# A change to a kernel

A Trainium2 kernel in raw Bass. Each change is traced through the code before it is run; then its result is given, and at the end why.

## The inputs

From the reference program:

~~~python
D_MODEL = 1024
BATCH = 1
SEQ = 256
DEPTH = 2
DEC_BATCH = 8
DEC_SEQ = 1
PAST_LEN = 1024
PAGE_SIZE = 128
N_HEADS = 8
N_KV_HEADS = 2
GROUP = N_HEADS // N_KV_HEADS
HEAD_DIM = 64
WINDOW = 128
ATTN_BLOCK = 128
ROPE_THETA = 10000.0
DN_HEADS = 4
DN_DK = 128
DN_DV = 128
CONV_W = 4
DN_CHUNK = 64
D_FF = 2816
EPS = 1e-6
ATTN_Q = N_HEADS * HEAD_DIM
ATTN_KV = N_KV_HEADS * HEAD_DIM
DN_QK = DN_HEADS * DN_DK
DN_V = DN_HEADS * DN_DV
CONV_DIM = 2 * DN_QK + DN_V
SPLIT_SIZES = (ATTN_Q, ATTN_KV, ATTN_KV, CONV_DIM, DN_V, DN_HEADS, DN_HEADS, D_MODEL, D_MODEL)
IN_COLS = sum(SPLIT_SIZES)
kernel_name = "hybrid_swa_sink_gated_deltanet_macaron_step"
_drawn_inputs = setup_inputs
def setup_inputs(seed: int = 0) -> dict:
    key = jax.random.key(seed)
    ks = jax.random.split(key, 24)
    nrm = jax.random.normal
    f32 = jnp.float32
    dt = jnp.exp(jax.random.uniform(ks[14], (DEPTH, DN_HEADS), minval=math.log(1e-3), maxval=math.log(1e-1)))
    return {
        "x_prompt": nrm(ks[0], (BATCH, SEQ, D_MODEL), f32),
        "x_sample": nrm(ks[1], (DEC_BATCH, DEC_SEQ, D_MODEL), f32),
        "cache_swa_k": nrm(ks[2], (DEPTH, DEC_BATCH, WINDOW, N_KV_HEADS, HEAD_DIM), f32),
        "cache_swa_v": nrm(ks[3], (DEPTH, DEC_BATCH, WINDOW, N_KV_HEADS, HEAD_DIM), f32),
        "state_dn": 0.05 * nrm(ks[4], (DEPTH, DEC_BATCH, DN_HEADS, DN_DK, DN_DV), f32),
        "state_conv": nrm(ks[5], (DEPTH, DEC_BATCH, CONV_W - 1, CONV_DIM), f32),
        "ffn1_norm": 1.0 + 0.02 * nrm(ks[6], (DEPTH, D_MODEL), f32),
        "ffn1_w_gate_up": nrm(ks[7], (DEPTH, D_MODEL, 2 * D_FF), f32) * D_MODEL ** -0.5,
        "ffn1_w_down": nrm(ks[8], (DEPTH, D_FF, D_MODEL), f32) * D_FF ** -0.5,
        "mix_norm": 1.0 + 0.02 * nrm(ks[9], (DEPTH, D_MODEL), f32),
        "w_in": nrm(ks[10], (DEPTH, D_MODEL, IN_COLS), f32) * D_MODEL ** -0.5,
        "q_norm": 1.0 + 0.02 * nrm(ks[11], (DEPTH, HEAD_DIM), f32),
        "k_norm": 1.0 + 0.02 * nrm(ks[12], (DEPTH, HEAD_DIM), f32),
        "attn_sinks": 0.5 * nrm(ks[13], (DEPTH, N_HEADS), f32),
        "conv_w": nrm(ks[15], (DEPTH, CONV_W, CONV_DIM), f32) * CONV_W ** -0.5,
        "dn_A_log": jnp.log(jax.random.uniform(ks[16], (DEPTH, DN_HEADS), minval=1.0, maxval=16.0)),
        "dn_dt_bias": dt + jnp.log(-jnp.expm1(-dt)),
        "dn_out_norm": 1.0 + 0.02 * nrm(ks[17], (DEPTH, DN_DV), f32),
        "w_attn_o": nrm(ks[18], (DEPTH, ATTN_Q, D_MODEL), f32) * ATTN_Q ** -0.5,
        "w_dn_o": nrm(ks[19], (DEPTH, DN_V, D_MODEL), f32) * DN_V ** -0.5,
        "w_out": nrm(ks[20], (DEPTH, D_MODEL, D_MODEL), f32) * D_MODEL ** -0.5,
        "ffn2_norm": 1.0 + 0.02 * nrm(ks[21], (DEPTH, D_MODEL), f32),
        "ffn2_w_gate_up": nrm(ks[22], (DEPTH, D_MODEL, 2 * D_FF), f32) * D_MODEL ** -0.5,
        "ffn2_w_down": nrm(ks[23], (DEPTH, D_FF, D_MODEL), f32) * D_FF ** -0.5,
    }
def setup_inputs(seed=0):
    import zlib
    import numpy as np
    out = dict(_drawn_inputs(seed))
    spreads = {}
    factors = {'ffn1_norm': 3.927,
     'q_norm': 31.858,
     'k_norm': 8.68,
     'attn_sinks': 56.016,
     'dn_out_norm': 28.328,
     'ffn2_norm': 5.007}
    for name, (base, spread) in spreads.items():
        noise = np.random.default_rng([zlib.crc32(name.encode()), seed]).standard_normal(out[name].shape)
        drawn = base * np.exp(spread * noise) if base else spread * noise
        out[name] = __import__('jax').numpy.asarray(drawn.astype(out[name].dtype))
    for name, factor in factors.items():
        out[name] = (out[name] * factor).astype(out[name].dtype)
    return out
~~~

## The kernel

This version passes the check below. Parts that the changes do not touch are left out, as marked.

~~~python
from contextlib import ExitStack
import numpy as np
import concourse.bass as bass
from concourse import mybir
F32 = mybir.dt.float32
F32R = mybir.dt.float32r
ACT = mybir.ActivationFunctionType
ALU = mybir.AluOpType
AX = mybir.AxisListType
P = 128
DEPTH, D_MODEL, D_FF = 2, 1024, 2816
T, B = 256, 8
N = T + B
PAST_LEN, WINDOW = 1024, 128
N_HEADS, N_KV, HEAD_DIM = 8, 2, 64
GROUP = N_HEADS // N_KV
H, DK, CONV_W = 4, 128, 4
# ... lines 18 to 56 left out
LEV_FIRST, DB = 4, 16
# ... lines 58 to 65 left out
    def __init__(self, sem, per_layer, before=0):
        self.sem, self.per_layer, self.before = sem, per_layer, before
    def at(self, layer, n):
        return layer * self.per_layer + (self.before + n)
class Steps:
    def __init__(self, sem, name, plan):
        self.sem, self.n = sem, 0
# ... lines 73 to 79 left out
    def at(self, layer, *name):
        return layer * max(self.seen.values(), default=1) + self.seen.get(name, 1)
def host_constants():
# ... lines 83 to 88 left out
    half = HEAD_DIM // 2
    for m in range(P):
        k = m + half if m % HEAD_DIM < half else m - half
        c[k, K_PERM + m] = -1.0 if m % HEAD_DIM < half else 1.0
        c[m, K_BLK2 + m // HEAD_DIM] = 1
    pos = np.concatenate([np.arange(T), np.full(B, PAST_LEN)]).astype(np.float32)
    inv = (1.0 / (np.float32(10000.0) ** (np.arange(half, dtype=np.float32) / half))).astype(np.float32)
    ang = pos[None] * inv[i % half][:, None]
# ... lines 97 to 101 left out
        at = K_LEV + 64 * (lv - LEV_FIRST)
# ... lines 103 to 151 left out
def host_params(a):
# ... lines 153 to 163 left out
    cw = a["conv_w"].reshape(DEPTH, CONV_W, 3, H, P)[:, :, [1, 0, 2]]
# ... lines 165 to 172 left out
def build(nc, stream, xT, params, consts, outs, ins, plan):
    ctx = ExitStack()
    with ctx:
# ... lines 176 to 207 left out
        def sig(name, per_layer, before=0):
            return Signal(ctx.enter_context(nc.semaphore(name)), per_layer, before)
        w_loaded = [ctx.enter_context(nc.semaphore(f"w_loaded{r}")) for r in range(RING)]
        w_head = sig("w_head", UNITS)
        w_tail = sig("w_tail", UNITS)
        w_used = sig("w_used", UNITS, 1)
# ... lines 214 to 223 left out
        par_ready = sig("par_ready", 1)
        x_done = sig("x_done", 24, 8)
        xh_done = sig("xh_done", 24, 8)
        xl_done = sig("xl_done", 24, 8)
        sq_done = sig("sq_done", 24, 8)
        acc_done = sig("acc_done", 24, 8)
        ss_ready = sig("ss_ready", 3)
        var_ready = sig("var_ready", 3)
        acc_clear = sig("acc_clear", 3, 1)
        rstd_ready = sig("rstd_ready", 3)
        rsb_ready = sig("rsb_ready", 3)
        rs_ready = sig("rs_ready", 3)
        gate_ready = sig("gate_ready", 2 * FT)
        glu_g = sig("glu_g", 2 * FT)
        glu_t = sig("glu_t", 2 * FT)
        glu_a = sig("glu_a", 2 * FT)
        glu_free = sig("glu_free", 2 * FT, RING)
        glu_h = sig("glu_h", 2 * FT)
        glu_hh = sig("glu_hh", 2 * FT)
        h_ready = sig("h_ready", 2 * FT, RING)
        out_ready = sig("out_ready", 12)
# ... lines 245 to 257 left out
        def split_half(L, u, half):
            mid = used_tiles(u) // 2
            if half:
# ... lines 261 to 293 left out
        def pe_spread(L, n):
            nc.tensor.wait_ge(rstd_ready.sem, rstd_ready.at(L, n + 1))
            for b in range(3):
                mm = nc.tensor.transpose(STAT[:, b * THIRD:(b + 1) * THIRD], rst[0:THIRD, b:b + 1].to_broadcast([THIRD, P]),
# ... lines 298 to 397 left out
        def hh_tile(f):
            return tile_of(hh, f) if isinstance(f, int) else hh[:, bass.ds(f * N, N)]
        def hl_tile(f):
            return tile_of(hl, f) if isinstance(f, int) else hl[:, bass.ds(f * N, N)]
# ... lines 402 to 454 left out
                    split_whole(L, u + 1, (u + 1) % RING)
        def act_down(L, ph):
            u0, e0 = (U_D1, U_D2)[ph], (0, 16)[ph]
            col = (C_MIX, C_N1NEXT)[ph]
            for m in range(KT):
                for u in {0: (0,), 1: (1, 2)}[m % 2]:
                    u += u0 + m // 2 * 3
                    split_head(L, u + AHEAD, (u + AHEAD) % RING, (u + AHEAD) // RING)
                act_operand(L, e0 + m, m, col)
        def steps(name):
            return Steps(ctx.enter_context(nc.semaphore(name)), name, plan)
        gt = place("gt", 16 * N, at=arena)
        z = place("z", H * N, at=arena + 16 * N)
        CW = T + 3 + B
        craw_at = arena + 20 * N
        craw = place("craw", 12 * CW, at=craw_at)
        cv_at = craw_at + -(-12 * CW // 8) * 8
        cv = place("cv", 12 * N, at=cv_at)
        top[0] = max(top[0], -(-(cv_at + 12 * N) // 8) * 8)
        mixh = place("mixh", KT * N, F32R, at=craw_at)
        assert KT * N <= 12 * CW
        mixl_v = place("mixl_v", 4 * N, F32R, at=cv_at + 8 * N)
        mixl_z = place("mixl_z", 4 * N, F32R, at=arena + 16 * N)
        act_scr, sq4, k_scr = gt[:, 0:4 * N], gt[:, 4 * N:8 * N], gt[:, 8 * N:9 * N]
        rope_a, rope_b, z_scr = gt[:, 9 * N:10 * N], gt[:, 10 * N:11 * N], gt[:, 11 * N:15 * N]
        crawv = place("crawv", 4 * CW, at=arena + 11 * N)
        assert 4 * CW <= 5 * N
        aq_at = top[0]
        aq = place("aq", 4 * N)
        oah = place("oah", 4 * N, F32R, at=aq_at)
        oal = place("oal", 4 * N, F32R, at=top[0])
        ak, av = place("ak", N), place("av", N)
        kT = place("kT", N)
        cst = place("cst", 12 * 3 * B)
        assert 3 * N + 12 * 3 * B >= 4 * N
        kc = place("kc", B * P)
        vc = place("vc", B * P)
        st_at = top[0] - 2 * B * P
        states = place("states", 2 * B * P, at=st_at)
        rows1 = place("rows1", 256, F32R, at=top[0])
        ktok, vtok = place("ktok", 3 * P), place("vtok", 3 * P)
        otok_at = top[0]
        otok = place("otok", 2 * 512)
        names = ("K", "T", "U", "Y", "B", "P")
        m0T_at = top[0] + 512
        M = [{n: place("m0" + n, 512) for n in names},
             {n: place("m1" + n, 512, at=craw_at + 512 * i) for i, n in enumerate(names)}]
        sm_at = top[0]
        smx = nc.alloc_sbuf_tensor_at("smx", [P, 4 * 384], F32, offset=base0 + 4 * gbuf_at)
        sm = [smx[:, 384 * i:384 * (i + 1)] for i in range(2)]
        ptb = [smx[:, 384 * (2 + i):384 * (3 + i)] for i in range(2)]
        drows = [place("drow0", B * P, F32R, at=craw_at), place("drow1", B * P, F32R, at=craw_at + 2 * 512),
                 place("drow2", B * P, F32R, at=gbuf_at), place("drow3", B * P, F32R, at=otok_at)]
        assert 2 * B * P <= 8 * N and 8 * N <= 5 * 512
# ... lines 509 to 516 stand in the diff
        ba8 = place("ba8", N)
        bt = place("bt", 24)
        small = place("small", 12 * 12)
        x2, ab, e1, lnv, sp_, g_, bet, th, negA, egx = [small[:, 12 * i:12 * (i + 1)] for i in range(10)]
        eg = place("eg", 24)
        kbs, hbs, rqg, btk = place("kbs", 8), place("hbs", 8), place("rqg", 8), place("btk", 8)
        dx, abc = place("dx", 64), place("abc", 64)
        pa_, pb_ = place("pa_", 96), place("pb_", 96)
        stp, sts = place("stp", 36), place("sts", 96)
        st, rkq = place("st", 80), place("rkq", 80)
        kq2, dgs = place("kq2", 64), place("dgs", 64)
        avar, arst = place("avar", 6), place("arst", 6)
        qvar, rqa = place("qvar", 16), place("rqa", 16)
        svar, srst = place("svar", 1), place("srst", 1)
        mx, nm, den, esk, rec = [place(n, 16) for n in ("mx", "nm", "den", "esk", "rec")]
        sT, sl, pts = place("sT", 64), place("sl", 130), place("pts", 64)
        rmat, pvs, oas = [place(n, 32) for n in ("rmat", "pvs", "oas")]
        prod, qsq = place("prod", 64), place("qsq", 64)
        smax, snm, sden, sesk, srec = [place(n, 1) for n in ("smax", "snm", "sden", "sesk", "srec")]
        oss, ovar, orst = place("oss", 8), place("ovar", 8), place("orst", 8)
        qkp, qkb, dlt, tmp32, osq, osv, osr = [place(n, 32) for n in ("qkp", "qkb", "dlt", "tmp32", "osq", "osv", "osr")]
        rows0 = place("rows0", 256, F32R, at=sq_at)
        kstk, dstk = place("kstk", 96, F32R), place("dstk", 96, F32R)
        assert base0 + 4 * top[0] <= nc.sbuf_usable_end, (top[0], nc.sbuf_usable_end)
        win_ready = sig("win_ready", 19)
        win_free = sig("win_free", 38, 2)
        pe_ba, pe_dn, pe_at, pe_sd = steps("pe_ba"), steps("pe_dn"), steps("pe_at"), steps("pe_sd")
        v_ba, v_conv, v_dn, v_at, v_sd = steps("v_ba"), steps("v_conv"), steps("v_dn"), steps("v_at"), steps("v_sd")
        a_ba, a_conv, a_dn, a_at, a_sd = steps("a_ba"), steps("a_conv"), steps("a_dn"), steps("a_at"), steps("a_sd")
        g_mix = steps("g_mix")
        v_gate, a_gate = steps("v_gate"), steps("a_gate")
        pe_ad, v_ad, a_ad = steps("pe_ad"), steps("v_ad"), steps("a_ad")
        d_cst, d_kc, d_vc = sig("d_cst", 16), sig("d_kc", 16), sig("d_vc", 16)
        d_state = [sig("d_state0", 16), sig("d_state1", 16)]
        d_stout = sig("d_stout", 64)
        d_conv = sig("d_conv", 32)
# ... lines 553 to 560 stand in the diff
        ident, ones = con[:, K_ID:K_ID + P], con[:, K_ONES:K_ONES + P]
        def turn(out, src):
            n = src.shape[0]
            if n == P and src.shape[1] == P:
                return TE.transpose(out, src, ident)
            return TE.matmul(out, src, con[0:n, K_ID:K_ID + n], start=True, stop=True)
        def mixl(m):
            return tile_of(mixl_v, m) if m < 4 else tile_of(mixl_z, m - 4)
        def hd4(t):
            return t.rearrange("p (h d) -> p h d", h=4)
        def hs(t, h):
            return t[:, h * P:(h + 1) * P]
        def cvt(group, h):
            n = {"q": 0, "k": 4, "v": 8}[group] + h
            return cv[:, n * N:(n + 1) * N]
        def craw1(i):
            return craw[:, i * CW:(i + 1) * CW] if i < 8 else crawv[:, (i - 8) * CW:(i - 7) * CW]
        def craw4(g):
            return (craw[:, 4 * g * CW:(4 * g + 4) * CW] if g < 2 else crawv[:, :]).rearrange("p (c w) -> p c w", c=4)
        def at_tile(i):
            return ORDER.index(i) + 1
        LAST_IN_CRAW = 1
        def cv4(group):
            n = {"q": 0, "k": 4, "v": 8}[group]
            return cv[:, n * N:(n + 4) * N].rearrange("p (h t) -> p h t", h=4)
        def bc(ap, n):
            return ap.unsqueeze(2).to_broadcast([ap.shape[0], ap.shape[1], n])
        def bcm(ap, n):
            return ap.unsqueeze(1).to_broadcast([ap.shape[0], n, ap.shape[1]])
        def tok(c):
            return slice(c * P, (c + 1) * P)
        BA_, B7 = banks[6], banks[7]
        CB = [(banks[2], banks[3]), (banks[4], banks[5])]
        def pe_win(L, i, mid):
            u, t0 = U_IN + i // 2, KT * (i % 2)
            if i % 2 == 0:
                wait_unit(L, u)
            TE.wait_ge(win_free.sem, win_free.at(L, i - 1))
            for k in range(KT):
                if k == KT // 2:
                    mid()
                for n in range(k, k + 4 if k % 4 == 0 else k):
                    if i == 8:
                        pe_stats(L, "k", n)
                    if i == 15:
                        pe_stats(L, "q", n)
                    if i == 20:
                        pe_q_stats(L, n)
                    if i == 22:
                        pe_s_scores(L, n)
                if i in (31, 32):
                    pe_pred(L, 0, 8 * (i - 31) + k)
                if i in (34, 35):
                    pe_pred(L, 1, 8 * (i - 34) + k)
# ... lines 615 to 717 left out
        def pool_conv_state(L):
            GE.wait_ge(d_cst.sem, d_cst.at(L, 16))
            GE.wait_ge(par_ready.sem, par_ready.at(L, 1))
            c4 = cst[:, :].rearrange("p (t c b) -> p t c b", t=3, c=12)
            pa, pb = [t[:, :].rearrange("p (c b) -> p c b", c=12) for t in (pa_, pb_)]
            for tap in range(CONV_W - 1):
                GE.tensor_tensor(pb if tap else pa, c4[:, tap], conv_w(0, 12, tap),
                                 ALU.mult).then_inc(g_mix.sem, g_mix.mark("mul", tap))
                if tap:
                    GE.wait_ge(g_mix.sem, g_mix.at(L, "mul", tap))
                    GE.tensor_tensor(pa, pa, pb, ALU.add).then_inc(g_mix.sem, g_mix.mark("add", tap))
                    GE.wait_ge(g_mix.sem, g_mix.at(L, "add", tap))
        def pool_conv(L, g):
            GE.wait_ge(win_free.sem, win_free.at(L, at_tile(4 * g + 3)))
            pa, pb = [t[:, 32 * g:32 * g + 32].rearrange("p (c b) -> p c b", c=4) for t in (pa_, pb_)]
            GE.tensor_tensor(pb, craw4(g)[:, :, T + 3:CW], conv_w(4 * g, 4, 3),
                             ALU.mult).then_inc(g_mix.sem, g_mix.mark("new", g))
            GE.wait_ge(g_mix.sem, g_mix.at(L, "new", g))
            GE.tensor_tensor(cv4(GRP[g])[:, :, T:N], pa, pb, ALU.add).then_inc(g_mix.sem, g_mix.mark("conv", g))
        def act_conv(L, g):
            grp = GRP[g]
            SE.wait_ge(v_conv.sem, v_conv.at(L, "tap3", 4 * g + 3))
            SE.wait_ge(g_mix.sem, g_mix.at(L, "conv", g))
# ... lines 741 to 778 left out
        def pool_stats(L, grp):
            o = {"k": 0, "q": 40}[grp]
            GE.wait_ge(v_dn.sem, v_dn.at(L, "ss", grp))
            GE.tensor_tensor(rkq[:, o:o + 8], st[:, o:o + 8], mhalf[:, 0:8], ALU.pow).then_inc(g_mix.sem, g_mix.mark("rsqrt", grp))
        def pool_stats_sample(L, grp):
            o = {"k": 8, "q": 48}[grp]
            GE.wait_ge(v_dn.sem, v_dn.at(L, "ss sample", grp))
            GE.tensor_tensor(rkq[0:32, o:o + 1], st[0:32, o:o + 1], mhalf[0:32, 0:1],
                             ALU.pow).then_inc(g_mix.sem, g_mix.mark("rsqrt sample", grp))
        def dve_q_factor(L):
            VE.wait_ge(g_mix.sem, g_mix.at(L, "rsqrt", "q"))
# ... lines 790 to 792 left out
        def dve_sample_diag(L):
            for n, grp, o in ((0, "k", 8), (1, "q", 48)):
                VE.wait_ge(g_mix.sem, g_mix.at(L, "rsqrt sample", grp))
# ... lines 796 to 808 left out
        def dve_decay_lhs(L, c):
            for h in range(H):
                VE.tensor_scalar(hs(M[c]["B"], h), con[:, K_LE:K_LE + P], g_[:, 4 * c + h:4 * c + h + 1], None,
                                 ALU.mult).then_inc(v_dn.sem, v_dn.mark("tg", c, h))
        def act_decay_lhs(L, c):
            SE.wait_ge(a_conv.sem, a_conv.at(L, "stage", LAST_IN_CRAW))
            SE.wait_ge(g_mix.sem, g_mix.at(L, "conv", LAST_IN_CRAW))
            SE.wait_ge(v_conv.sem, v_conv.at(L, "tap3", 4 * LAST_IN_CRAW + 3))
            SE.wait_ge(v_ba.sem, v_ba.at(L, "g"))
            for h in range(H):
                SE.activation(hs(M[c]["B"], h), con[:, K_LE:K_LE + P], ACT.Copy,
                              scale=g_[:, 4 * c + h:4 * c + h + 1]).then_inc(a_dn.sem, a_dn.mark("tg", c, h))
        def pe_decay(L, c):
            if c:
                TE.wait_ge(a_dn.sem, a_dn.at(L, "tg", c, 3))
            else:
                TE.wait_ge(v_dn.sem, v_dn.at(L, "tg", c, 3))
            for h in range(H):
                mm = TE.matmul(hs(CB[c][0], h), hs(M[c]["B"], h), con[:, K_GT:K_GT + P], start=True, stop=True)
            mm.then_inc(pe_dn.sem, pe_dn.mark("D", c))
        def act_decay(L, c):
            SE.wait_ge(pe_dn.sem, pe_dn.at(L, "D", c))
            SE.activation(M[c]["P"][:, :], CB[c][0][:, :], ACT.Exp).then_inc(a_dn.sem, a_dn.mark("E", c))
        def dve_decay(L, c):
            VE.wait_ge(a_dn.sem, a_dn.at(L, "E", c))
            VE.tensor_tensor(hd4(M[c]["P"][:, :]), hd4(M[c]["P"][:, :]), bcm(con[:, K_TRIL:K_TRIL + P], 4),
                             ALU.mult).then_inc(v_dn.sem, v_dn.mark("E", c))
        def pe_turn(L, c, src, bank, name, wait):
            TE.wait_ge(wait[0].sem, wait[0].at(L, *wait[1]))
            for h in range(H):
                mm = TE.transpose(hs(bank, h), src(h), ident)
            mm.then_inc(pe_dn.sem, pe_dn.mark(name, c))
        def pe_k_turn(L, c):
            TE.wait_ge(a_dn.sem, a_dn.at(L, "E", c))
            pe_turn(L, c, lambda h: cvt("k", h)[:, tok(c)], CB[c][0], "k tok", (v_conv, ("silu", 0)))
        def act_K(L, c):
            SE.wait_ge(pe_dn.sem, pe_dn.at(L, "k tok", c))
            SE.copy(M[c]["K"][:, :], CB[c][0][:, :]).then_inc(a_dn.sem, a_dn.mark("K", c))
        def dve_k_factor(L):
            VE.wait_ge(g_mix.sem, g_mix.at(L, "rsqrt", "k"))
            VE.scalar_tensor_tensor(out=hbs[:, :], in0=bet[:, 0:8], scalar=0.5, in1=rkq[:, 0:8], op0=ALU.mult,
                                    op1=ALU.mult).then_inc(v_dn.sem, v_dn.mark("hb"))
            VE.wait_ge(v_dn.sem, v_dn.at(L, "hb"))
            VE.scalar_tensor_tensor(out=btk[:, :], in0=hbs[:, :], scalar=2.0, in1=rkq[:, 0:8], op0=ALU.mult,
                                    op1=ALU.mult).then_inc(v_dn.sem, v_dn.mark("btk"))
        def kraw(c, h):
            return cvt("k", h)[:, tok(c)]
        def pe_kk(L, c):
            TE.wait_ge(a_dn.sem, a_dn.at(L, "K", c))
            for h in range(H):
                mm = TE.matmul(hs(CB[c][0], h), kraw(c, h), kraw(c, h), start=True, stop=True)
            mm.then_inc(pe_dn.sem, pe_dn.mark("kk", c))
        def dve_A(L, c):
            VE.wait_ge(pe_dn.sem, pe_dn.at(L, "kk", c))
            VE.wait_ge(v_dn.sem, v_dn.at(L, "E", c))
            VE.wait_ge(v_dn.sem, v_dn.at(L, "btk"))
            for h in range(H):
                VE.scalar_tensor_tensor(out=hs(M[c]["Y"], h), in0=hs(CB[c][0], h), scalar=btk[:, 4 * c + h:4 * c + h + 1],
                                        in1=hs(M[c]["P"], h), op0=ALU.mult, op1=ALU.mult).then_inc(v_dn.sem, v_dn.mark("A", c, h))
        def pe_B(L, c):
            pe_turn(L, c, lambda h: hs(M[c]["Y"], h), CB[c][1], "B", (v_dn, ("A", c, 3)))
# ... lines 870 to 902 stand in the diff
                GE.wait_ge(g_mix.sem, g_mix.at(L, "sub", c, j - 1))
                GE.tensor_tensor(p, bc(a[:, j + 1:DB, j], j + 1), bcm(t[:, j, 0:j + 1], m),
                                 ALU.mult).then_inc(g_mix.sem, g_mix.mark("prod", c, j))
                GE.wait_ge(g_mix.sem, g_mix.at(L, "prod", c, j))
# ... lines 907 to 924 stand in the diff
        def even(t, h, s):
            return hs(t, h).rearrange("p (n two e) -> p n two e", two=2, e=s)[:, :, 0]
        def pe_Y(L, c, lv):
            TE.wait_ge(a_dn.sem, a_dn.at(L, "U", c, lv - 1))
            for h in range(H):
                mm = TE.matmul(CB[c][0][:, 64 * h:64 * h + 64], hs(M[c]["B"], h), even(M[c]["T"], h, 2 ** lv),
                               start=True, stop=True)
            mm.then_inc(pe_dn.sem, pe_dn.mark("Y", c, lv))
        def dve_Y(L, c, lv):
            VE.wait_ge(pe_dn.sem, pe_dn.at(L, "Y", c, lv))
            VE.tensor_tensor(hd4(M[c]["Y"][:, 0:256]), hd4(CB[c][0][:, 0:256]),
                             bcm(con[:, K_LEV + 64 * (lv - LEV_FIRST):K_LEV + 64 * (lv - LEV_FIRST) + 64], 4),
                             ALU.mult).then_inc(v_dn.sem, v_dn.mark("Y", c, lv))
        def pe_Z(L, c, lv):
            TE.wait_ge(v_dn.sem, v_dn.at(L, "Y", c, lv))
            TE.wait_ge(a_dn.sem, a_dn.at(L, "U", c, lv - 1))
            for h in range(H):
                if lv == 6:
                    mm = TE.matmul(CB[c][1][0:64, 64 * h:64 * h + 64], M[c]["Y"][:, 64 * h:64 * h + 64],
                                   hs(M[c]["U"], h)[:, 64:128], start=True, stop=True)
                else:
                    mm = TE.matmul(CB[c][1][:, 64 * h:64 * h + 64], hs(M[c]["U"], h), M[c]["Y"][:, 64 * h:64 * h + 64],
                                   start=True, stop=True)
            mm.then_inc(pe_dn.sem, pe_dn.mark("Z", c, lv))
        def dve_Z(L, c, lv):
            VE.wait_ge(pe_dn.sem, pe_dn.at(L, "Z", c, lv))
            if lv == 6:
                t = hd4(M[c]["U"][0:64, :])[:, :, 64:128]
                VE.tensor_tensor(t, t, hd4(CB[c][1][0:64, 0:256]), ALU.subtract).then_inc(v_dn.sem, v_dn.mark("T", c, lv))
                return
            s = 2 ** lv
            t = M[c]["T"][:, :].rearrange("p (n two e) -> p n two e", two=2, e=s)[:, :, 0]
            VE.tensor_tensor(t, t, CB[c][1][:, 0:256].rearrange("p (n e) -> p n e", e=s),
                             ALU.subtract).then_inc(v_dn.sem, v_dn.mark("T", c, lv))
        def pe_U(L, c, lv):
            pe_turn(L, c, lambda h: hs(M[c]["T"], h), CB[c][0], f"U{lv}", (v_dn, ("T", c, lv)))
        def act_U(L, c, lv):
            SE.wait_ge(pe_dn.sem, pe_dn.at(L, f"U{lv}", c))
            SE.copy(M[c]["U"][:, :], CB[c][0][:, :]).then_inc(a_dn.sem, a_dn.mark("U", c, lv))
        QKB = BA_
        def pe_qk_product(L, c):
            TE.wait_ge(v_conv.sem, v_conv.at(L, "silu", 1))
            if c:
                TE.wait_ge(a_dn.sem, a_dn.at(L, "PT", 0))
            else:
                TE.wait_ge(a_at.sem, a_at.at(L, "vtok"))
            for h in range(H):
                mm = TE.matmul(hs(QKB, h), cvt("q", h)[:, tok(c)], kraw(c, h), start=True, stop=True)
            mm.then_inc(pe_dn.sem, pe_dn.mark("qk", c))
        def dve_qk(L, c):
            VE.wait_ge(pe_dn.sem, pe_dn.at(L, "qk", c))
            VE.wait_ge(v_dn.sem, v_dn.at(L, "rq"))
            for h in range(H):
                VE.scalar_tensor_tensor(out=hs(M[c]["P"], h), in0=hs(QKB, h), scalar=rkq[:, 40 + 4 * c + h:41 + 4 * c + h],
                                        in1=hs(M[c]["P"], h), op0=ALU.mult, op1=ALU.mult).then_inc(v_dn.sem, v_dn.mark("P", c, h))
# ... lines 980 to 983 left out
            SE.copy(M[c]["P"][:, :], QKB[:, :]).then_inc(a_dn.sem, a_dn.mark("PT", c))
        def pe_v_turn(L, c):
            TE.wait_ge(v_dn.sem, v_dn.at(L, "T", c, 6))
            pe_turn(L, c, lambda h: cvt("v", h)[:, tok(c)], CB[c][1], "v tok", (v_conv, ("silu", 2)))
        def dve_bV(L, c):
            VE.wait_ge(pe_dn.sem, pe_dn.at(L, "v tok", c))
            VE.wait_ge(a_dn.sem, a_dn.at(L, "K", c))
            VE.tensor_tensor(hd4(M[c]["B"][:, :]), hd4(CB[c][1][:, :]), bc(hbs[:, 4 * c:4 * c + 4], P),
                             ALU.mult).then_inc(v_dn.sem, v_dn.mark("bV", c))
            if c:
                VE.wait_ge(pe_dn.sem, pe_dn.at(L, "Z", c, 6))
                VE.tensor_tensor(hd4(M[c]["T"][:, :]), hd4(M[c]["K"][:, :]), bc(kbs[:, 4 * c:4 * c + 4], P),
                                 ALU.mult).then_inc(v_dn.sem, v_dn.mark("Kb"))
            VE.tensor_tensor(hd4(M[c]["Y"][:, :]), hd4(M[c]["K"][:, :]), bc(eg[:, 8 + 4 * c:12 + 4 * c], P),
                             ALU.mult).then_inc(v_dn.sem, v_dn.mark("Kdec", c))
        def pe_u0(L):
            TE.wait_ge(v_dn.sem, v_dn.at(L, "Kdec", 1))
            TE.wait_ge(v_dn.sem, v_dn.at(L, "T", 0, 6))
            TE.wait_ge(v_dn.sem, v_dn.at(L, "T", 1, 6))
            for h in range(H):
                mm = TE.matmul(hs(CB[0][0], h), hs(M[0]["U"], h), hs(M[0]["B"], h), start=True, stop=True)
            mm.then_inc(pe_dn.sem, pe_dn.mark("u0"))
            for h in range(H):
# ... lines 1007 to 1012 left out
            SE.activation(M[0]["T"][:, :], CB[1][1][:, :], ACT.Copy, scale=-1.0).then_inc(a_dn.sem, a_dn.mark("wT"))
        def pe_S1(L):
            TE.wait_ge(a_dn.sem, a_dn.at(L, "u0"))
            for h in range(H):
                mm = TE.matmul(hs(CB[0][0], h), hs(M[0]["Y"], h), hs(M[0]["K"], h), start=True, stop=True)
            mm.then_inc(pe_dn.sem, pe_dn.mark("S1"))
            for h in range(H):
# ... lines 1020 to 1027 left out
        def pe_u1(L):
            TE.wait_ge(a_dn.sem, a_dn.at(L, "S1"))
            for h in range(H):
# ... lines 1031 to 1033 left out
            for h in range(H):
# ... lines 1035 to 1039 left out
        def dve_qS(L):
            VE.wait_ge(pe_dn.sem, pe_dn.at(L, "qS"))
            VE.tensor_tensor(hd4(M[0]["P"][:, :]), hd4(CB[1][1][:, :]), bc(rqg[:, 4:8], P),
                             ALU.mult).then_inc(v_dn.sem, v_dn.mark("qS"))
        def pe_o1(L):
            TE.wait_ge(a_dn.sem, a_dn.at(L, "u1"))
            TE.wait_ge(v_dn.sem, v_dn.at(L, "o", 0))
            for h in range(H):
                mm = TE.matmul(hs(CB[0][1], h), hs(M[1]["P"], h), hs(M[1]["K"], h), start=True, stop=True)
            mm.then_inc(pe_dn.sem, pe_dn.mark("o1"))
            for h in range(H):
                mm = TE.matmul(hs(CB[0][0], h), hs(M[1]["Y"], h), hs(M[1]["K"], h), start=True, stop=True)
            mm.then_inc(pe_dn.sem, pe_dn.mark("S2"))
        def dve_o1(L):
# ... lines 1054 to 1057 left out
            for h in range(H):
                VE.scalar_tensor_tensor(out=hs(M[0]["K"], h), in0=hs(M[0]["U"], h), scalar=eg[:, 20 + h:21 + h],
                                        in1=hs(CB[0][0], h), op0=ALU.mult, op1=ALU.add).then_inc(v_dn.sem, v_dn.mark("S2", h))
        def act_onorm(L, c):
            SE.wait_ge(v_dn.sem, v_dn.at(L, "o", c))
            for h in range(H):
                SE.activation(hs(M[0][("T", "Y")[c]], h), hs(M[c]["B"], h), ACT.Square,
# ... lines 1065 to 1068 left out
        def pool_onorm(L):
            GE.wait_ge(v_dn.sem, v_dn.at(L, "ovar"))
            GE.tensor_tensor(orst[:, :], ovar[:, :], mhalf[:, 0:8], ALU.pow).then_inc(g_mix.sem, g_mix.mark("orst"))
        def dve_oscale(L):
            VE.wait_ge(g_mix.sem, g_mix.at(L, "orst"))
            for c in range(2):
                VE.tensor_tensor(hd4(M[c]["B"][:, :]), hd4(M[c]["B"][:, :]), bc(orst[:, 4 * c:4 * c + 4], P),
                                 ALU.mult).then_inc(v_dn.sem, v_dn.mark("on", c))
# ... lines 1077 to 1082 left out
        def dve_oT(L, c):
# ... lines 1084 to 1087 left out
            VE.tensor_tensor(z4[:, :, tok(c)], hd4(CB[1][c][:, :]), z4[:, :, tok(c)],
# ... lines 1089 to 1135 left out
        def pool_k(L):
            GE.wait_ge(v_at.sem, v_at.at(L, "kvar"))
            GE.tensor_tensor(arst[:, :], avar[:, :], mhalf[:, 0:6], ALU.pow).then_inc(g_mix.sem, g_mix.mark("k rsqrt"))
# ... lines 1139 to 1144 left out
        def dve_k_norm(L):
            VE.wait_ge(pe_at.sem, pe_at.at(L, "k tok"))
            VE.wait_ge(g_mix.sem, g_mix.at(L, "k rsqrt"))
# ... lines 1148 to 1192 left out
        def dve_q_sq(L):
            VE.wait_ge(a_at.sem, a_at.at(L, "q sq", 3))
            for kv in range(2):
                half = slice(64 * kv, 64 * kv + 64)
                VE.tensor_copy(qsq[half, 32 * kv:32 * kv + 32].rearrange("p (t b) -> p t b", t=4),
                               sq4.rearrange("p (h t) -> p h t", h=4)[half, :, T:N]).then_inc(v_at.sem, v_at.mark("q sq", kv))
# ... lines 1199 to 1209 left out
        def dve_q_stats(L):
# ... lines 1211 to 1214 left out
            for kv in range(2):
                half = slice(64 * kv, 64 * kv + 64)
                VE.tensor_copy(qsq[half, 32 * kv:32 * kv + 32].rearrange("p (t b) -> p t b", t=4),
                               aq[:, :].rearrange("p (t n) -> p t n", t=4)[half, :, T:N]).then_inc(v_at.sem, v_at.mark("q both", kv))
            for kv in range(2):
                half = slice(64 * kv, 64 * kv + 64)
                VE.tensor_tensor(prod[half, 32 * kv:32 * kv + 32].rearrange("p (t b) -> p t b", t=4),
                                 aq[:, :].rearrange("p (t n) -> p t n", t=4)[half, :, T:N], bcm(kT[half, T:N], 4),
                                 ALU.mult).then_inc(v_at.sem, v_at.mark("prod", kv))
        def pool_q(L):
            GE.wait_ge(v_at.sem, v_at.at(L, "svar"))
            GE.tensor_tensor(rqa[:, :], qvar[:, :], mhalf[:, 0:16], ALU.pow).then_inc(g_mix.sem, g_mix.mark("q rsqrt"))
            GE.tensor_tensor(srst[0:64, :], svar[0:64, :], mhalf[0:64, 0:1], ALU.pow).then_inc(g_mix.sem, g_mix.mark("s rsqrt"))
        def pe_s_scores(L, b):
# ... lines 1229 to 1232 left out
            if b == B - 1:
                TE.wait_ge(v_at.sem, v_at.at(L, "prod", 1))
                TE.matmul(BA_[0:64, 64:65], prod[:, :], one_col, start=True, stop=True).then_inc(pe_at.sem, pe_at.mark("s scores"))
        def dve_q_scale(L):
            VE.wait_ge(g_mix.sem, g_mix.at(L, "q rsqrt"))
            VE.tensor_scalar(rqa[:, :], rqa[:, :], HEAD_DIM ** -0.5, None, ALU.mult).then_inc(v_at.sem, v_at.mark("rqa"))
        def dve_s_scores(L):
            VE.wait_ge(pe_at.sem, pe_at.at(L, "s scores"))
            VE.tensor_copy(sT[:, :], BA_[:, 0:64]).then_inc(v_at.sem, v_at.mark("sT"))
            VE.wait_ge(g_mix.sem, g_mix.at(L, "s rsqrt"))
# ... lines 1243 to 1289 left out
        def dve_s_pv(L):
            VE.wait_ge(pe_at.sem, pe_at.at(L, "s pv"))
            for kv in range(2):
                half = slice(64 * kv, 64 * kv + 64)
                mm = VE.tensor_tensor(oas[half, :], BA_[half, 352 + 32 * kv:384 + 32 * kv], pvs[half, :], ALU.add)
            mm.then_inc(v_at.sem, v_at.mark("oas"))
        def pe_scores(L, p):
# ... lines 1297 to 1304 left out
            for kv, half in enumerate(halves):
                TE.matmul(banks[6 + kv][:, 0:P], q[half, 0:P], kT[half, 0:P], start=True, stop=True)
            for kv, half in enumerate(halves):
                TE.matmul(banks[6 + kv][:, P:3 * P], q[half, P:T], kT[half, 0:T], start=True,
# ... lines 1309 to 1362 left out
                VE.tensor_tensor(o3, o3, bc(rec[:, 8 * b:8 * b + 8], HEAD_DIM), ALU.mult).then_inc(v_at.sem, v_at.mark("on", b))
# ... lines 1364 to 1368 left out
                TE.wait_ge(v_at.sem, v_at.at(L, "on", b))
# ... lines 1370 to 1491 left out
                TE.wait_ge(v_sd.sem, v_sd.at(L, "on"))
# ... lines 1493 to 1517 left out
        def pool_onorm_sample(L):
            GE.wait_ge(v_sd.sem, v_sd.at(L, "osv"))
            GE.tensor_tensor(osr[0:32, 0:1], osv[0:32, 0:1], mhalf[0:32, 0:1], ALU.pow).then_inc(g_mix.sem, g_mix.mark("osr"))
        def dve_o_diag(L):
            VE.wait_ge(g_mix.sem, g_mix.at(L, "osr"))
# ... lines 1523 to 1530 left out
            VE.tensor_tensor(tmp32[:, :], tmp32[:, :], banks[3][:, 160:192], ALU.mult).then_inc(v_sd.sem, v_sd.mark("on"))
            VE.wait_ge(v_sd.sem, v_sd.at(L, "on"))
# ... lines 1533 to 1589 left out
        def pe_slot(L, s):
# ... lines 1591 to 1599 left out
            for c, s0 in ((0, LEV0), (1, LEV1)):
                if s == s0 - 1:
                    pe_U0(L, c)
                if s0 <= s < s0 + 8:
                    (pe_Y, pe_Z, pe_U)[(s - s0) % 3](L, c, (s - s0) // 3 + LEV_FIRST)
# ... lines 1605 to 1683 left out
        def dve_levels(L, s):
            for c, s0 in ((0, LEV0), (1, LEV1)):
                if s0 <= s < s0 + 8 and (s - s0) % 3 < 2:
                    (dve_Y, dve_Z)[(s - s0) % 3](L, c, (s - s0) // 3 + LEV_FIRST)
# ... lines 1688 to 1801 left out
        def act_levels(L, s):
            for c, s0 in ((0, LEV0), (1, LEV1)):
                if s0 - 1 <= s < s0 + 8 and (s - s0) % 3 == 2:
                    act_U(L, c, (s - s0) // 3 + LEV_FIRST)
        def act_slot(L, s):
# ... lines 1807 to 1817 left out
            if s == 19:
                act_decays(L)
            if s in (11, 25, 41):
                act_stage(L, (11, 25, 41).index(s))
            if s == 26:
                act_conv(L, 1)
            if s == 28:
                act_decay(L, 1)
                act_conv_sq(L, 1)
                act_v_tok(L)
            if s == 31:
                act_q_sq(L, 0)
            if s == 33:
                act_q_sq(L, 1)
            if s == 35:
                act_PT(L, 0)
            if s == 37:
                act_q_sq(L, 3)
            if s == 44:
                act_z(L)
                act_conv_out(L)
            for p in range(4):
                if s == 52 + 5 * p:
                    act_exp(L, 2 * p)
                if s == 53 + 5 * p:
                    act_exp(L, 2 * p + 1)
                if s == 54 + 5 * p:
                    act_probs(L, 2 * p)
                if s == 55 + 5 * p:
                    act_pv(L, 2 * p)
                    act_probs(L, 2 * p + 1)
                if s == 56 + 5 * p:
                    act_pv(L, 2 * p + 1)
            if s == 52:
                act_states_in(L, 0)
            if s == 57:
                act_u0(L)
            if s == 58:
                act_S1(L)
            if s == 59:
                act_u1(L)
            if s == 61:
                act_onorm(L, 0)
                act_onorm(L, 1)
                act_states_in(L, 1)
            if s == 66:
                act_s2_out(L)
                act_rows(L, 0)
            if s >= 49 and s % 4 == 1 and (s - 49) // 4 < 7:
                act_gate(L, (s - 49) // 4)
            if s == 73:
                act_oa(L)
            if s == 75:
                act_gate(L, 7)
# ... lines 1872 to 1886 stand in the diff
            if s == 36:
                act_q_sq(L, 2)
            if s == 38:
                act_PT(L, 1)
            if s == 71:
                act_sink(L)
            if s == 41:
                act_kv_out(L)
            if s == 74:
                act_rows(L, 1)
            if s == 27:
                act_decay_lhs(L, 1)
            if s == 48:
                act_s_soft(L)
            if s == 17:
                act_K(L, 0)
            if s == 29:
                act_K(L, 1)
            if s == 32:
                act_B(L, 1)
        def pool_slot(L, s):
# ... lines 1908 to 1914 stand in the diff
                pool_stats_sample(L, "k")
                pool_stats_sample(L, "q")
            if s == 41:
                pool_q(L)
            if s == 62:
                pool_onorm(L)
            if s == 31:
                pool_stats(L, "q")
            if s == 24:
                pool_k(L)
            if s == 73:
                pool_onorm_sample(L)
        def act_loads(L):
            SE.dma_start(cst[:, :], ins["cst"][L, :, :]).then_inc(d_cst.sem, 16)
            SE.dma_start(kc[:, :], ins["kct"][L, :, :]).then_inc(d_kc.sem, 16)
            SE.dma_start(vc[:, :], ins["vct"][L, :, :]).then_inc(d_vc.sem, 16)
        def act_stage(L, g):
            SE.copy(stp[:, 12 * g:12 * g + 12].rearrange("p (c t) -> p c t", c=4), craw4(g)[:, :, T:T + 3])
            SE.copy(sts[:, 32 * g:32 * g + 32].rearrange("p (c b) -> p c b", c=4),
                    craw4(g)[:, :, T + 3:CW]).then_inc(a_conv.sem, a_conv.mark("stage", g))
        def act_conv_out(L):
            SE.wait_ge(a_conv.sem, a_conv.at(L, "stage", 2))
            SE.dma_start(outs["convp"][L, :, :], stp[:, :]).then_inc(d_conv.sem, 16)
            SE.dma_start(outs["convs"][L, :, 24 * B:36 * B], sts[:, :]).then_inc(d_conv.sem, 16)
        def act_kv_out(L):
            SE.wait_ge(v_at.sem, v_at.at(L, "ktok"))
            SE.wait_ge(a_at.sem, a_at.at(L, "vtok"))
            for name, t in (("k", ktok), ("v", vtok)):
                SE.dma_start(outs[name + "p"][L, :, :], t[:, P:2 * P]).then_inc(d_kv.sem, 16)
                SE.dma_start(outs[name + "s"][L, :, WINDOW - 1, :], t[0:B, 2 * P:3 * P]).then_inc(d_kv.sem, 16)
        def act_states_in(L, r):
            if r == 0:
                SE.wait_ge(pe_at.sem, pe_at.at(L, "s pv"))
            else:
                SE.wait_ge(pe_dn.sem, pe_dn.at(L, "qS"))
            SE.dma_start((states, states2)[r][:, :], ins["states"][L, :, r * 2 * B * P:(r + 1) * 2 * B * P]
                         ).then_inc(d_state[r].sem, 16)
        def act_s2_out(L):
            SE.wait_ge(v_dn.sem, v_dn.at(L, "S2", 3))
            SE.dma_start(outs["dnp"][L, :, :], M[0]["K"][:, :]).then_inc(d_s2.sem, 16)
        def act_out_done(L):
            for s in (d_conv, d_kv, d_s2, d_stout):
                SE.wait_ge(s.sem, s.at(L, s.per_layer))
        def pe_mix(L):
            TE.wait_ge(consts_in, 16)
            pe_ba_product(L)
            pe_sums(L, 1)
            for i in range(W_IN_TILES):
                if i == 0:
                    pe_win(L, 0, lambda: None)
                else:
                    pe_win(L, i, lambda: (pe_spread(L, 1) if i == 1 else None, pe_slot(L, 2 * i)))
                pe_slot(L, 2 * i + 1)
            for m, branch in ((0, "a"), (1, "a"), (0, "d"), (1, "d")):
# ... lines 1969 to 2084 left out
        def _(sp):
# ... lines 2086 to 2091 left out
            half = KT * P
            sp.dma_start(raw[:, 0:half], stream[0][:, 0:half]).then_inc(first_loaded, 16)
            for n in (0, 2):
                sp.dma_start(x[:, 2 * n * N:2 * (n + 1) * N], xT[:, 2 * n * N:2 * (n + 1) * N]).then_inc(x_in[n], 16)
            sp.dma_start(raw[:, half:2 * half], stream[0][:, half:2 * half]).then_inc(w_loaded[0], 16)
# ... lines 2097 to 2111 left out
        def _(pool):
            nc.gpsimd.memset(mhalf[:, :], -0.5).then_inc(ready0, 1)
            pool.wait_ge(ready0, 9)
            for L in range(DEPTH):
                g_mix.layer()
# ... lines 2117 to 2172 left out
        def _(dve):
# ... lines 2174 to 2177 left out
            nc.vector.memset(prod[:, :], 0.0).then_inc(ready0, 1)
# ... lines 2179 to 2222 left out
def kernel(**inputs):
# ... lines 2224 to 2228 left out
    conv = a["state_conv"].reshape(DEPTH, B, CONV_W - 1, 3, H, P)[:, :, :, [1, 0, 2]]
    arrays = {
# ... lines 2231 to 2239 left out
        "states": a["state_dn"].transpose(0, 3, 2, 1, 4).reshape(DEPTH, DK, H * B * DK).copy(),
    }
    shapes = {
# ... lines 2243 to 2245 left out
        "dnp": (DEPTH, DK, H * DK), "dns": (DEPTH, DK, H * B * DK),
# ... lines 2247 to 2249 left out
    for _ in range(2):
        nc = bacc.Bacc("TRN2", target_bir_lowering=False, num_devices=1)
        args = {k: nc.dram_tensor(k, v.shape, F32, kind="ExternalInput").ap() for k, v in arrays.items()}
        outs = {k: nc.dram_tensor("out_" + k, s, F32, kind="ExternalOutput").ap() for k, s in shapes.items()}
# ... lines 2254 to 2257 left out
    def conv_rows(t, n):
        t = t.reshape(DEPTH, P, 3, H, 3, n)[:, :, [1, 0, 2]]
        return t.transpose(0, 5, 4, 2, 3, 1).reshape(DEPTH, n, 3, 12 * P)
    return (y[:T].reshape(1, T, D_MODEL), y[T:].reshape(B, 1, D_MODEL),
            r["out_kp"].reshape(DEPTH, 1, WINDOW, *heads), r["out_vp"].reshape(DEPTH, 1, WINDOW, *heads),
            r["out_dnp"].reshape(DEPTH, 1, DK, H, DK).transpose(0, 1, 3, 2, 4), conv_rows(r["out_convp"], 1),
            r["out_ks"].reshape(DEPTH, B, WINDOW, *heads), r["out_vs"].reshape(DEPTH, B, WINDOW, *heads),
            r["out_dns"].reshape(DEPTH, DK, H, B, DK).transpose(0, 3, 2, 1, 4), r["out_convs"].reshape(DEPTH, P, 3, 3, H, B)[:, :, :, [1, 0, 2]].transpose(0, 5, 2, 3, 4, 1).reshape(DEPTH, B, 3, 12 * P))
~~~

## The check

Each version is built for the chip and then run in the instruction-level simulator with its race detector on. The run must end, and the outputs must be finite and agree with the reference within bounds. A version can fail by a data race, a semaphore race, a deadlock, NaN or inf, wrong values, a read of memory that it has not written, or a refusal by the build. The simulator fills memory that was never written with NaN and refuses most reads of bytes that still belong to an earlier tile. The race detector takes semaphore waits and drains, with what follows from them, as order. Queue order serves between TensorE's matmuls and transposes, except in the row-tile case below; on another engine it does not order a compute instruction's write after an earlier compute instruction's read, whatever the distance. It also counts as data races, when nothing orders them, two engines on one PSUM bank and 32-partition quadrant, reads included; two matmuls from different row tiles of one tiling mode into one bank and quadrant; and two Pool instructions in which different Q7 cores both read or both write the same 16 partitions, the cores being counted from each operand's start partition. A wait on an engine's compute instruction covers its earlier compute instructions. Most reads of SBUF or PSUM bytes last written under another tensor's name are refused, padding included.

## Change 1, to the kernel above

~~~diff
--- before.py
+++ after.py
@@ -509,8 +509,9 @@
         dblk = nc.alloc_sbuf_tensor_at("dblk", [P, DB * DB], F32, offset=base0 + 4 * gbuf_at)
         dinv = nc.alloc_sbuf_tensor_at("dinv", [P, DB * DB], F32, offset=base0 + 4 * (gbuf_at + DB * DB))
         dtmp = nc.alloc_sbuf_tensor_at("dtmp", [P, DB * DB // 4], F32, offset=base0 + 4 * (gbuf_at + 2 * DB * DB))
-        a_dram = [nc.dram_tensor(f"a_dram{c}", (P, H * P), F32, kind="Internal").ap() for c in range(2)]
-        t_dram = [nc.dram_tensor(f"t_dram{c}", (P, H * P), F32, kind="Internal").ap() for c in range(2)]
+        HSTEP = P * P + P
+        a_dram = [nc.dram_tensor(f"a_dram{c}", (H, HSTEP), F32, kind="Internal").ap() for c in range(2)]
+        t_dram = [nc.dram_tensor(f"t_dram{c}", (H, HSTEP), F32, kind="Internal").ap() for c in range(2)]
         states2 = nc.alloc_sbuf_tensor_at("states2", [P, 2 * B * P], F32, offset=base0 + 4 * cv_at)
         odh = place("odh", H * N, F32R, at=m0T_at)
         odl = place("odl", H * N, F32R, at=m0T_at + 4 * N)
@@ -553,8 +554,8 @@
         d_kv = sig("d_kv", 64)
         d_s2 = sig("d_s2", 16)
         d_zero = ctx.enter_context(nc.semaphore("d_zero"))
-        d_aout, d_ain = sig("d_aout", 32), sig("d_ain", 128)
-        d_tout, d_tin = sig("d_tout", 128), sig("d_tin", 32)
+        d_aout, d_ain, d_tout, d_tin = [[sig(f"{n}{c}", 16) for c in range(2)]
+                                        for n in ("d_aout", "d_ain", "d_tout", "d_tin")]
         d_shift = ctx.enter_context(nc.semaphore("d_shift"))
         TE, VE, SE, GE = nc.tensor, nc.vector, nc.scalar, nc.gpsimd
         one_col = con[:, K_ONES:K_ONES + 1]
@@ -870,33 +871,32 @@
         def act_B(L, c):
             SE.wait_ge(pe_dn.sem, pe_dn.at(L, "B", c))
             SE.copy(M[c]["B"][:, :], CB[c][1][:, :]).then_inc(a_dn.sem, a_dn.mark("B", c))
-        def blocks(t, c, h):
-            n = P // DB
-            return bass.AP(t[c].tensor, h * P, [[DB * H * P + DB, n], [H * P, DB], [1, DB]])
+        def blocks(t, c):
+            return bass.AP(t[c].tensor, 0, [[DB * P + DB, H * P // DB], [P, DB], [1, DB]])
+        def matrices(t, c):
+            return bass.AP(t[c].tensor, 0, [[P, P], [HSTEP, H], [1, P]])
         def act_zero_dram(L):
             SE.wait_ge(ready0, 9)
+            half = P // 2
             for c in range(2):
-                SE.dma_start(t_dram[c].rearrange("p (r e) -> p r e", e=64),
-                             prod[:, :].unsqueeze(1).to_broadcast([P, H * P // 64, 64])).then_inc(d_zero, 16)
+                for h in range(H):
+                    SE.dma_start(bass.AP(t_dram[c].tensor, h * HSTEP, [[P, P], [half, 2], [1, half]]),
+                                 prod[:, :].unsqueeze(1).to_broadcast([P, 2, half])).then_inc(d_zero, 16)
         def act_A_out(L, c):
             SE.wait_ge(v_dn.sem, v_dn.at(L, "A", c, 3))
-            SE.dma_start(a_dram[c], M[c]["Y"][:, :]).then_inc(d_aout.sem, 16)
-        def act_A_in(L, c):
-            SE.wait_ge(d_aout.sem, d_aout.at(L, 16 * c + 16))
-            if c:
-                SE.wait_ge(g_mix.sem, g_mix.at(L, "solved", 0))
-            for h in range(H):
-                SE.dma_start(dblk[8 * h:8 * h + 8, :].rearrange("p (i j) -> p i j", i=DB),
-                             blocks(a_dram, c, h)).then_inc(d_ain.sem, 16)
+            SE.dma_start(matrices(a_dram, c), hd4(M[c]["Y"][:, :])).then_inc(d_aout[c].sem, 16)
+        def pool_A_in(L, c):
+            GE.wait_ge(d_aout[c].sem, d_aout[c].at(L, 16))
+            GE.dma_start(dblk[0:H * P // DB, :].rearrange("p (i j) -> p i j", i=DB), blocks(a_dram, c)).then_inc(d_ain[c].sem, 16)
         def pool_solve(L, c):
             n = H * P // DB
             a, t = [x[0:n, :].rearrange("p (i j) -> p i j", i=DB) for x in (dblk, dinv)]
             if c:
-                GE.wait_ge(d_tout.sem, d_tout.at(L, 64))
+                GE.wait_ge(d_tout[0].sem, d_tout[0].at(L, 16))
             GE.memset(dinv[0:n, :], 0.0).then_inc(g_mix.sem, g_mix.mark("zero", c))
             GE.wait_ge(g_mix.sem, g_mix.at(L, "zero", c))
             GE.memset(dinv[0:n, ::DB + 1], 1.0).then_inc(g_mix.sem, g_mix.mark("sub", c, -1))
-            GE.wait_ge(d_ain.sem, d_ain.at(L, 64 * c + 64))
+            GE.wait_ge(d_ain[c].sem, d_ain[c].at(L, 16))
             for j in range(DB - 1):
                 m = DB - 1 - j
                 p = dtmp[0:n, 0:m * (j + 1)].rearrange("p (i k) -> p i k", i=m)
@@ -907,18 +907,16 @@
                 name = ("sub", c, j) if j < DB - 2 else ("solved", c)
                 GE.tensor_tensor(t[:, j + 1:DB, 0:j + 1], t[:, j + 1:DB, 0:j + 1], p,
                                  ALU.subtract).then_inc(g_mix.sem, g_mix.mark(*name))
-        def act_T_out(L, c):
+        def pool_T_out(L, c):
             if L == 0 and c == 0:
-                SE.wait_ge(d_zero, 32)
-            SE.wait_ge(g_mix.sem, g_mix.at(L, "solved", c))
-            for h in range(H):
-                SE.dma_start(blocks(t_dram, c, h), dinv[8 * h:8 * h + 8, :].rearrange("p (i j) -> p i j", i=DB)
-                             ).then_inc(d_tout.sem, 16)
-        def act_T_in(L, c):
-            SE.wait_ge(d_tout.sem, d_tout.at(L, 64 * c + 64))
-            SE.dma_start(M[c]["T"][:, :], t_dram[c]).then_inc(d_tin.sem, 16)
+                GE.wait_ge(d_zero, 128)
+            GE.wait_ge(g_mix.sem, g_mix.at(L, "solved", c))
+            GE.dma_start(blocks(t_dram, c), dinv[0:H * P // DB, :].rearrange("p (i j) -> p i j", i=DB)).then_inc(d_tout[c].sem, 16)
+        def pool_T_in(L, c):
+            GE.wait_ge(d_tout[c].sem, d_tout[c].at(L, 16))
+            GE.dma_start(hd4(M[c]["T"][:, :]), matrices(t_dram, c)).then_inc(d_tin[c].sem, 16)
         def pe_U0(L, c):
-            TE.wait_ge(d_tin.sem, d_tin.at(L, 16 * c + 16))
+            TE.wait_ge(d_tin[c].sem, d_tin[c].at(L, 16))
             for h in range(H):
                 mm = TE.transpose(hs(CB[c][0], h), hs(M[c]["T"], h), ident)
             mm.then_inc(pe_dn.sem, pe_dn.mark(f"U{LEV_FIRST - 1}", c))
@@ -1872,15 +1870,8 @@
                 act_od(L)
             if s == 42:
                 act_conv(L, 2)
-            for c, s0 in ((0, 22), (1, 32)):
-                if s == s0:
-                    act_A_out(L, c)
-                if s == s0 + 2:
-                    act_A_in(L, c)
-                if s == (30, 42)[c]:
-                    act_T_out(L, c)
-                if s == (32, 44)[c]:
-                    act_T_in(L, c)
+            if s in (22, 32):
+                act_A_out(L, (22, 32).index(s))
             if s == 22:
                 act_k_sq(L)
                 act_B(L, 0)
@@ -1908,7 +1899,11 @@
             if s in (9, 25, 40):
                 pool_conv(L, (9, 25, 40).index(s))
             if s in (25, 34):
-                pool_solve(L, (25, 34).index(s))
+                c = (25, 34).index(s)
+                pool_A_in(L, c)
+                pool_solve(L, c)
+                pool_T_out(L, c)
+                pool_T_in(L, c)
             if s == 17:
                 pool_stats(L, "k")
             if s == 32:
~~~

### Trace

1. Hunks in order.
 - `a_dram` and `t_dram` change from (128, 512) to (4, HSTEP), HSTEP = 16512.
 - `d_aout`, `d_ain`, `d_tout`, `d_tin` become pairs, 16 per layer each.
 - `blocks` loses its head argument, and `matrices` is new.
 - `act_zero_dram` issues 8 DMAs instead of 2, all on `d_zero`.
 - `act_A_out` stores through `matrices`.
 - `act_A_in`, `act_T_out`, `act_T_in` become `pool_A_in`, `pool_T_out`, `pool_T_in`. They touch `dblk`, `dinv`, `M[c]["T"]` and `t_dram`.
 - `pool_solve` and `pe_U0` wait on the new semaphores.
 - ScalarE keeps only `act_A_out` at slots 22 and 32. Pool runs all four of its parts at slots 25 and 34.

2. Does `blocks` still name the diagonal blocks? The outer step is 16*128+16 = 2064, with count 512/16 = 32. Block b of head 0 must start at row 16b, column 16b, so 16b*128+16b = 2064b. Partition 7 starts at 14448. Partition 8 starts at 16512 = HSTEP, which is head 1, block 0. Partition 31 starts at 63984 and its last element is 63984+15*128+15 = 65919. The tensor holds 66048. The extra 128 words per head are what make one stride serve all heads, and the layout is right.

3. Does `matrices` agree with it? Its index is 128p + 16512h + e, shape [128, 4, 128], matching `hd4(M[c]["Y"])`. The last element is 16256+49536+127 = 65919. Element (16b+i, 16b+j) of head h lands at h*HSTEP+2064b+128i+j, exactly where `blocks` reads it. The largest offset inside a head is 16383 on both views, so the padding at 16384 to 16511 is never read.

4. Are the off-diagonal parts of `t_dram` written before `pool_T_in` reads them? Each zeroing DMA covers base h*HSTEP with [[128,128],[64,2],[1,64]], 16384 consecutive words, and the source is `prod` broadcast to [128, 2, 64]. Two tensors times four heads is 8 DMAs, 8*16 = 128, and `GE.wait_ge(d_zero, 128)` takes the whole count. The Trainium skill's DMA page says only the full count shows that all data landed; with all eight complete it is reached, and no partial value is used. The c = 1 store and layer 1 come later on Pool, and solved blocks overwrite only diagonal blocks. The call site of `act_zero_dram` is left out.

5. The zeroing DMAs read `prod`, and VectorE later writes it in `dve_q_stats`. ScalarE used to wait on `d_zero` before the slot-37 `act_q_sq`, which `dve_q_sq` waits for. Is that order lost? Pool now waits for 128 at slot 25, then marks "rsqrt","q" at slot 31. `dve_q_factor` waits for that mark and feeds `dve_qk`, which needs "rq". `act_PT(L, 0)` at ScalarE slot 35 copies that result after its turn on TensorE, ahead of slot 37. The level chain from `d_tin[0]` gives a second path. The waits inside `act_PT` and just before the `prod` writes are left out, but the printed producers put Pool's wait first.

6. Semaphore values. In layer 0 `d_aout[0]` reaches 16 and the wait is at(0,16) = 16; in layer 1 it reaches 32 and the wait is 32. The other seven count alike, with one DMA per layer each. No two in-flight DMAs share one, apart from the zeroing group that is waited for in full. Layer 1 increments come only after layer 0's consumer, since A(1) of layer 1 depends on everything PE and DVE took from `d_tin`.

7. `dblk` is rewritten by DMA for c = 1 while solve 0 might still be reading it. The old `SE.wait_ge(... "solved", 0)` is gone. `pool_T_out(L, 0)` contains `GE.wait_ge(g_mix.sem, g_mix.at(L, "solved", c))` on the same queue, ahead of the slot-34 DMA. That wait covers every earlier solve instruction, so the read is closed.

8. `dinv`: the c = 1 memset waits `d_tout[0]` at 16, so the store of c = 0 has finished reading it. For c = 0 the first memset now comes after a wait for `d_aout[0]`, which is stronger than before. The solve loop, j = 0, a middle j = 7 and j = 14, keeps its "sub" and "prod" waits; "solved" is marked at j = 14, and `pool_T_out` waits for it before the DMA reads `dinv`.

9. Slots are reused later: `smx` covers `dblk`, `dinv` and `dtmp`. ScalarE formerly waited for `d_tout` itself. Now `d_tout[1]` precedes `pool_T_in(1)`, then `d_tin[1]`, `pe_U0(1)` and `act_U`. `LEV1` is left out; the softmax slots start at 52, and the old T_in at slot 44 sets the level start near there. The first `act_U` of c = 1 is in slot LEV1-1, ahead of the level work.

10. `M[1]["T"]` lies over `craw`, and its load moves from slot 44 to 34. Can conv readers of `craw` still be active? `act_decay_lhs(L, 1)` at slot 27 waits for "stage" 1, "conv" 1 and "tap3" 7. `act_A_out(1)` is issued later on ScalarE, Pool waits for its completion, and the load follows that. Group 2 sits in `crawv`, elsewhere. For `M[0]["T"]`, layer 0's `odh` readers are VectorE's `dve_od` and PE work, earlier than the kk products that feed A(0) of layer 1. No printed access uses "T" between the old and new load points.

11. `M[c]["Y"]` is read by the A_out DMA and overwritten by `dve_Y`. The path d_aout, d_ain, solved, d_tout, d_tin, PE, `act_U`, `pe_Y`, `dve_Y` is unbroken.

12. Deadlock: does Pool block something its own wait needs? At slot 25 `pool_conv` for group 1 comes first, so `act_conv(L, 1)` at slot 26 can go. `pool_A_in(0)` needs ScalarE slot 22, whose A(0) needs VectorE's "btk", which needs "rsqrt","k" from Pool slot 17. At slot 34 Pool needs ScalarE slot 32, with `pool_stats` q (31) and the sample factors (32) already issued. Conv group 2 at slot 40 serves `act_conv` at 42. No cycle appears, and mark order on `g_mix` is unchanged.

13. Legality: Pool DMAs are the software-generated kind, fp32 to fp32, SBUF and DRAM only, with no transpose. SBUF operands take partitions from dim 0 (32 or 128), and inner runs are contiguous. Each load has 512 runs. Four more semaphores are added; the total is not printed, and the chip has 256. No SBUF is added.

14. The change should pass. The riskiest access is the early Pool load into `M[1]["T"]` over `craw`, closed by the three waits in `act_decay_lhs` followed by `GE.wait_ge(d_aout[c].sem, ...)`. Residual risk lies in left-out lines that may have leaned on ScalarE's removed waits.

Verdict before the run: it passes the check (chance of passing: 82 in 100).

### Result

The version passed the check.

## Why change 1 passed

A near version failed with a semaphore race:

~~~text
SemaphoreRace: Activation (I-961) increments semaphore 173:d_aout from 16 to 32 and is not ordered after Pool (I-274)'s wait for it >= 16, which can be met by Activation (I-912) (incremented it to 16) and also by this update: on hardware the wait may pass after either.
~~~

From that version to this one (the hunks that bear on the fault; one other is left out):

~~~diff
--- before.py
+++ after.py
@@ -885,17 +885,17 @@
         def act_A_out(L, c):
             SE.wait_ge(v_dn.sem, v_dn.at(L, "A", c, 3))
-            SE.dma_start(matrices(a_dram, c), hd4(M[c]["Y"][:, :])).then_inc(d_aout.sem, 16)
+            SE.dma_start(matrices(a_dram, c), hd4(M[c]["Y"][:, :])).then_inc(d_aout[c].sem, 16)
         def pool_A_in(L, c):
-            GE.wait_ge(d_aout.sem, d_aout.at(L, 16 * c + 16))
-            GE.dma_start(dblk[0:H * P // DB, :].rearrange("p (i j) -> p i j", i=DB), blocks(a_dram, c)).then_inc(d_ain.sem, 16)
+            GE.wait_ge(d_aout[c].sem, d_aout[c].at(L, 16))
+            GE.dma_start(dblk[0:H * P // DB, :].rearrange("p (i j) -> p i j", i=DB), blocks(a_dram, c)).then_inc(d_ain[c].sem, 16)
         def pool_solve(L, c):
             n = H * P // DB
             a, t = [x[0:n, :].rearrange("p (i j) -> p i j", i=DB) for x in (dblk, dinv)]
             if c:
-                GE.wait_ge(d_tout.sem, d_tout.at(L, 16))
+                GE.wait_ge(d_tout[0].sem, d_tout[0].at(L, 16))
             GE.memset(dinv[0:n, :], 0.0).then_inc(g_mix.sem, g_mix.mark("zero", c))
             GE.wait_ge(g_mix.sem, g_mix.at(L, "zero", c))
             GE.memset(dinv[0:n, ::DB + 1], 1.0).then_inc(g_mix.sem, g_mix.mark("sub", c, -1))
-            GE.wait_ge(d_ain.sem, d_ain.at(L, 16 * c + 16))
+            GE.wait_ge(d_ain[c].sem, d_ain[c].at(L, 16))
             for j in range(DB - 1):
                 m = DB - 1 - j
@@ -912,10 +912,10 @@
                 GE.wait_ge(d_zero, 128)
             GE.wait_ge(g_mix.sem, g_mix.at(L, "solved", c))
-            GE.dma_start(blocks(t_dram, c), dinv[0:H * P // DB, :].rearrange("p (i j) -> p i j", i=DB)).then_inc(d_tout.sem, 16)
+            GE.dma_start(blocks(t_dram, c), dinv[0:H * P // DB, :].rearrange("p (i j) -> p i j", i=DB)).then_inc(d_tout[c].sem, 16)
         def pool_T_in(L, c):
-            GE.wait_ge(d_tout.sem, d_tout.at(L, 16 * c + 16))
-            GE.dma_start(hd4(M[c]["T"][:, :]), matrices(t_dram, c)).then_inc(d_tin.sem, 16)
+            GE.wait_ge(d_tout[c].sem, d_tout[c].at(L, 16))
+            GE.dma_start(hd4(M[c]["T"][:, :]), matrices(t_dram, c)).then_inc(d_tin[c].sem, 16)
         def pe_U0(L, c):
-            TE.wait_ge(d_tin.sem, d_tin.at(L, 16 * c + 16))
+            TE.wait_ge(d_tin[c].sem, d_tin[c].at(L, 16))
             for h in range(H):
                 mm = TE.transpose(hs(CB[c][0], h), hs(M[c]["T"], h), ident)
~~~

The easiest place to break is the handoff of the A store. In the kernel before the change, `act_A_in` waited for `d_aout` on ScalarE, the engine that issued both stores, and the c = 0 wait (slot 24) stood ahead of the c = 1 store (slot 32) on that queue. The change moves this wait to Pool, and ScalarE at slot 32 waits only for `v_dn` "A" before storing; no printed line holds it behind Pool's wait for `d_aout`.

The near version kept one `d_aout` for both c. Its message names the result: Activation raises it from 16 to 32 with no order after Pool's wait for 16, which either update can meet. Here `[sig(f"{n}{c}", 16) for c in range(2)]` with `.then_inc(d_aout[c].sem, 16)` sends the c = 1 store elsewhere. The next increment of `d_aout[0]` is layer 1's, after Pool's load, solve and store, `d_tin[0]`, `pe_U0` and the work built on them.

The rule behind the message: an increment that could meet a wait, and that the wait did not count, must be ordered after the wait or after the increments that the wait counted. The Trainium skill's DMA page gives the chip side: two DMAs in flight on one semaphore can fill a count before the first has fully landed, so each in-flight slot needs its own. Whether the two stores overlap on a chip is not run.

The trace in hindsight. The forecast was right. Step 6 decided it: each semaphore gets one DMA per layer, no two in-flight DMAs share one except the `d_zero` group waited for in full, and layer 1's increments follow layer 0's consumer. It did not say that the wait had left the storing engine, which is what the split answers. The pass settles, for the simulator, the doubts of steps 5, 9 and 10: the `prod` reads, the reuse of `smx`, and the early load over `craw`. Step 5 rested partly on the left-out body of `act_PT`, step 9 on the left-out `LEV1`, and step 4 on a left-out call site.

To carry over. When a wait on a DMA semaphore moves from the issuing engine to another engine, check that the issuer's next increment of that semaphore is ordered after the moved wait or after the increments that the wait counts. If it is ordered after neither, give the two transfers separate semaphores or put that increment behind the wait.
